# A change to a kernel

A Trainium2 kernel in Tile. Each change is traced through the code before it is run; then its result is given, and at the end why.

## The inputs

From the reference program:

~~~python
D_MODEL = 2048
BATCH = 1
SEQ = 256
DEPTH = 1
HEAD_DIM = 128
N_HEADS_DSA = 8
N_HEADS_MOBA = 8
KV_LATENT = 256
IDX_HEADS = 16
IDX_DIM = 64
DSA_TOPK_MAX = 256
MOBA_BLOCK = 256
MOBA_TOPK_MAX = 3
N_MEM = 256
N_HEADS_MEM = 4
D_FF = -(-8 * D_MODEL // (3 * 256)) * 256
ATTN_Q_BLOCK = 128
MOBA_Q_BLOCK = 64
DSA_WIDTH = N_HEADS_DSA * HEAD_DIM
MOBA_WIDTH = N_HEADS_MOBA * HEAD_DIM
MEM_WIDTH = N_HEADS_MEM * HEAD_DIM
SPLIT_SIZES = (DSA_WIDTH, KV_LATENT, IDX_HEADS * IDX_DIM, IDX_DIM, IDX_HEADS,
               MOBA_WIDTH, MOBA_WIDTH, MOBA_WIDTH, D_MODEL, D_MODEL)
IN_WIDTH = sum(SPLIT_SIZES)
ALPHA = (2.0 * DEPTH) ** 0.25
BETA = (8.0 * DEPTH) ** -0.25
LN_EPS = 1e-5
kernel_name = 'hybrid_dsa_moba_gated_deepnorm'
_drawn_inputs = setup_inputs
def setup_inputs(seed: int = 0) -> dict:
    key = jax.random.key(seed)
    ks = jax.random.split(key, 20)
    f32 = jnp.float32
    def nrm(k, shape, scale):
        return jax.random.normal(k, shape, f32) * scale
    v_off = sum(SPLIT_SIZES[:7])
    col_scale = jnp.ones((IN_WIDTH,), f32).at[v_off:v_off + MOBA_WIDTH].set(BETA)
    kv_scale = jnp.ones((2 * MEM_WIDTH,), f32).at[MEM_WIDTH:].set(BETA)
    return {
        'x': nrm(ks[0], (BATCH, SEQ, D_MODEL), 1.0),
        'mem': nrm(ks[1], (BATCH, N_MEM, D_MODEL), 1.0),
        'w_in': nrm(ks[2], (DEPTH, D_MODEL, IN_WIDTH), D_MODEL ** -0.5) * col_scale,
        'b_gate': nrm(ks[3], (DEPTH, 2, D_MODEL), 0.02),
        'kv_norm_g': 1.0 + nrm(ks[4], (DEPTH, KV_LATENT), 0.02),
        'idx_k_norm_g': 1.0 + nrm(ks[5], (DEPTH, IDX_DIM), 0.02),
        'idx_k_norm_b': nrm(ks[6], (DEPTH, IDX_DIM), 0.02),
        'w_uk': nrm(ks[7], (DEPTH, N_HEADS_DSA, HEAD_DIM, KV_LATENT), HEAD_DIM ** -0.5),
        'w_uv': nrm(ks[8], (DEPTH, N_HEADS_DSA, KV_LATENT, HEAD_DIM), BETA * KV_LATENT ** -0.5),
        'w_o_dsa': nrm(ks[9], (DEPTH, DSA_WIDTH, D_MODEL), BETA * DSA_WIDTH ** -0.5),
        'w_o_moba': nrm(ks[10], (DEPTH, MOBA_WIDTH, D_MODEL), BETA * MOBA_WIDTH ** -0.5),
        'w_out': nrm(ks[11], (DEPTH, D_MODEL, D_MODEL), BETA * D_MODEL ** -0.5),
        'w_q_mem': nrm(ks[12], (DEPTH, D_MODEL, MEM_WIDTH), D_MODEL ** -0.5),
        'w_kv_mem': nrm(ks[13], (DEPTH, D_MODEL, 2 * MEM_WIDTH), D_MODEL ** -0.5) * kv_scale,
        'w_o_mem': nrm(ks[14], (DEPTH, MEM_WIDTH, D_MODEL), BETA * MEM_WIDTH ** -0.5),
        'w_ffn_in': nrm(ks[15], (DEPTH, D_MODEL, 2 * D_FF), BETA * D_MODEL ** -0.5),
        'w_ffn_out': nrm(ks[16], (DEPTH, D_FF, D_MODEL), BETA * D_FF ** -0.5),
        'ln_g': 1.0 + nrm(ks[17], (DEPTH, 3, D_MODEL), 0.02),
        'ln_b': nrm(ks[18], (DEPTH, 3, D_MODEL), 0.02),
    }
def setup_inputs(seed=0):
    import zlib
    import numpy as np
    out = dict(_drawn_inputs(seed))
    spreads = {}
    factors = {'b_gate': 8.0, 'kv_norm_g': 8.0, 'idx_k_norm_g': 8.0, 'idx_k_norm_b': 8.0}
    for name, (base, spread) in spreads.items():
        noise = np.random.default_rng([zlib.crc32(name.encode()), seed]).standard_normal(out[name].shape)
        drawn = base * np.exp(spread * noise) if base else spread * noise
        out[name] = __import__('jax').numpy.asarray(drawn.astype(out[name].dtype))
    for name, factor in factors.items():
        out[name] = (out[name] * factor).astype(out[name].dtype)
    return out
~~~

## The kernel

This version passes the check below.

~~~python
from contextlib import ExitStack
import numpy as np
import concourse.bass as bass
import concourse.tile as tile
from concourse import mybir
from concourse._compat import with_exitstack
from concourse.masks import make_identity
F32 = mybir.dt.float32
F32R = mybir.dt.float32r
AF = mybir.ActivationFunctionType
ALU = mybir.AluOpType
AX = mybir.AxisListType
P = 128
S = 256
NT = S // P
D = 2048
ND = D // P
HD = 128
NH = 8
LAT = 256
IH = 16
IDIM = 64
TOPK = min(256, S // 4)
NMH = 4
DFF = 5632
C_QD, C_KV, C_QI = 0, 1024, 1280
C_KI, C_QM, C_KM, C_VM = 2304, 2384, 3408, 4432
C_GA, C_GB = 5456, 7504
ALPHA = float(2.0 ** 0.25)
EPS = 1e-5
SCALE = float(HD ** -0.5)
BIG = 1e30
TAKEN = -3e38
KC = 2
NTURN = 2
W = 512
class Side:
    def __init__(self):
        self.queue = []
    def add(self, gen):
        self.queue.append(gen)
    def step(self, n=1):
        while n > 0 and self.queue:
            try:
                next(self.queue[0])
                n -= 1
            except StopIteration:
                self.queue.pop(0)
    def finish(self):
        while self.queue:
            self.step(1)
@with_exitstack
def trunk(ctx: ExitStack, tc: tile.TileContext, a, out: bass.AP):
    nc = tc.nc
    const = ctx.enter_context(tc.tile_pool(name="const", bufs=1))
    big = ctx.enter_context(tc.tile_pool(name="big", bufs=16))
    stream = ctx.enter_context(tc.tile_pool(name="stream", bufs=3))
    work = ctx.enter_context(tc.tile_pool(name="work", bufs=2))
    acc = ctx.enter_context(tc.tile_pool(name="acc", bufs=4, space=bass.MemoryType.PSUM))
    aux = ctx.enter_context(tc.tile_pool(name="aux", bufs=4, space=bass.MemoryType.PSUM))
    dram = ctx.enter_context(tc.tile_pool(name="dram", bufs=4, space=bass.MemoryType.DRAM))
    side = Side()
    last = [None]
    later = []
    def flush():
        for g in list(later):
            try:
                next(g)
            except StopIteration:
                later.remove(g)
    count = [0]
    def nm(s):
        count[0] += 1
        return f"{s}_{count[0]}"
    def b8(dtype=F32R):
        return big.tile([P, D], dtype, tag="b8", name=nm("b8"))
    def ps_aux(dtype=F32):
        return aux.tile([P, W], dtype, tag="aux", name=nm("aux"))
    def ps_acc():
        return acc.tile([P, W], F32, tag="acc", name=nm("acc"))
    def stage(dtype=F32):
        return work.tile([P, W], dtype, tag="stage", name=nm("stage"), bufs=4)
    def f(ap):
        return ap.bitcast(F32)
    class Quad:
        def __init__(self, k=4, t=256):
            self.t = b8()
            self.mixed = False
            self.hi = self.t[:, :1024].rearrange("p (k t) -> p k t", k=k)
            self.lo = self.t[:, 1024:].rearrange("p (k t) -> p k t", k=k)
    def split(hi, lo, src, eng=None):
        nc.scalar.activation(hi, src, AF.Copy)
        (eng or nc.vector).tensor_tensor(lo, src, f(hi), op=ALU.subtract)
    ident = const.tile([P, P], F32, name="ident")
    make_identity(nc, ident)
    identr = const.tile([P, P], F32R, name="identr")
    nc.vector.tensor_copy(identr, ident)
    mhalf = const.tile([P, 1], F32, name="mhalf")
    nc.gpsimd.memset(mhalf, -0.5)
    dist, dsel = [], []
    for tt in range(NT):
        k = P * (tt + 1)
        di = const.tile([P, k], F32, name=f"dist{tt}")
        nc.gpsimd.iota(di, pattern=[[-1, k]], base=tt * P, channel_multiplier=1,
                       allow_small_or_imprecise_dtypes=True)
        nc.gpsimd.affine_select(out=di, in_=di, pattern=[[-1, k]], compare_op=ALU.is_ge, fill=BIG,
                                base=tt * P, channel_multiplier=1)
        dist.append(di)
        dsel.append(const.tile([P, k], F32, name=f"dsel{tt}"))
    def row_of(src, n, name):
        t = const.tile([P, n], F32, name=name)
        nc.sync.dma_start(t, src.partition_broadcast(P))
        return t
    def bias_chunk(src):
        t = work.tile([P, W], F32, tag="bias", name=nm("bias"), bufs=3)
        nc.sync.dma_start(t, src.partition_broadcast(P))
        return t
    def rstd(dst, var, scale):
        nc.gpsimd.tensor_scalar(dst, var, scale, EPS, op0=ALU.mult, op1=ALU.add)
        nc.gpsimd.tensor_tensor(dst, dst, mhalf, op=ALU.pow)
    def to_quad(q, tt, src):
        p = ps_aux()
        for i in range(4):
            nc.tensor.transpose(p[:, i * P:(i + 1) * P], src[:, i * P:(i + 1) * P], ident)
        sl = slice(tt * P, (tt + 1) * P)
        pv = p.rearrange("p (k t) -> p k t", k=4)
        split(q.hi[:, :, sl], q.lo[:, :, sl], pv)
    def later_quad(q, tt, src):
        to_quad(q, tt, src)
        yield
    def turn(q, src, mixed=True, step=4):
        q.mixed = mixed
        t = work.tile([P, S // 32, P], F32, tag="turn", name=nm("turn"), bufs=NTURN)
        for i in range(4):
            nc.sync.dma_start(t[32 * i:32 * i + 32], src[:, i * P:(i + 1) * P].rearrange("(t i) c -> i t c", i=32))
        yield
        tr = work.tile([P, 4, S], F32, tag="tr", name=nm("tr"))
        v = t.rearrange("p t (j k) -> p k t j", k=4) if mixed else t.rearrange("p t (k j) -> p k t j", k=4)
        for k in range(0, 4, step):
            ks = slice(k, k + step)
            for i in range(k, k + step):
                nc.vector.transpose(tr[:, i, :], v[:, i])
            nc.scalar.activation(q.hi[:, ks, :], tr[:, ks, :], AF.Copy)
            yield
            nc.vector.tensor_tensor(q.lo[:, ks, :], tr[:, ks, :], f(q.hi[:, ks, :]), op=ALU.subtract)
    def spill():
        return dram.tile([S, W], F32, tag="spill", name=nm("spill"))
    def keep(d, tt, src):
        nc.sync.dma_start(d[tt * P:(tt + 1) * P, :], src)
    def chunk_in(pieces, c, n, held=False, mixed=False, fine=None, eng=None):
        raw = stream.tile([P, KC, W], F32, tag="raw", name=nm("raw"), bufs=4)
        at = 0
        for w in pieces:
            m = w.shape[1]
            if mixed:
                g = c * KC // 4
                rows = w[g * W:(g + 1) * W, :].rearrange("(p k) n -> p k n", k=4)[:, c * KC % 4:c * KC % 4 + KC, :]
            else:
                rows = w[c * KC * P:(c + 1) * KC * P, :].rearrange("(k p) n -> p k n", p=P)
            for k in ([slice(i, i + 1) for i in range(KC)] if fine else [slice(0, KC)]):
                last[0] = nc.sync.dma_start(raw[:, k, at:at + m], rows[:, k, :])
                if fine:
                    next(fine, None)
            at += m
        t = b8() if held else stream.tile([P, D], F32R, tag="hl", name=nm("hl"))
        hi, lo = [t[:, i * KC * W:(i + 1) * KC * W].rearrange("p (k n) -> p k n", k=KC) for i in range(2)]
        for k in ([slice(i, i + 1) for i in range(KC)] if fine else [slice(0, KC)]):
            split(hi[:, k, :n], lo[:, k, :n], raw[:, k, :n], eng)
        return hi, lo
    def chunk_mm(o, act, tt, c, kts, n, w):
        hi, lo = w
        sl = slice(tt * P, (tt + 1) * P)
        for kk in range(KC):
            k = c * KC + kk
            q = act[k // 4]
            xh, xl = q.hi[:, k % 4, sl], q.lo[:, k % 4, sl]
            nc.tensor.matmul(o[:, :n], xh, hi[:, kk, :n], start=k == 0, stop=False)
            nc.tensor.matmul(o[:, :n], xh, lo[:, kk, :n], start=False, stop=False)
            nc.tensor.matmul(o[:, :n], xl, hi[:, kk, :n], start=False, stop=k == kts - 1)
    def product(act, pieces, steps=1, before=None, first=None, seq=0, stream_seq=0, done=None):
        n = sum(w.shape[1] for w in pieces)
        kts = pieces[0].shape[0] // P
        nchunk = kts // KC
        out = [ps_acc() for _ in range(NT)]
        for c in range(nchunk - seq):
            w = chunk_in(pieces, c, n, mixed=act[c * KC // 4].mixed, fine=first if c == 0 else None)
            if first is not None and c == 0:
                for _ in first:
                    pass
            if before is not None:
                before(c)
            for tt in range(NT):
                chunk_mm(out[tt], act, tt, c, kts, n, w)
            flush()
            side.step(steps)
        if seq:
            ws = []
            for i, c in enumerate(range(nchunk - seq, nchunk)):
                ws.append(chunk_in(pieces, c, n, held=i >= stream_seq, mixed=act[c * KC // 4].mixed, eng=nc.gpsimd if i % 4 == 2 else None))
                chunk_mm(out[0], act, 0, c, kts, n, ws[-1])
                side.step(steps)
            done(0, out[0])
            for i, c in enumerate(range(nchunk - seq, nchunk)):
                chunk_mm(out[1], act, 1, c, kts, n, ws[i])
                side.step(steps)
            done(1, out[1])
        elif done is not None:
            for tt in range(NT):
                done(tt, out[tt])
        return out
    def mm3(o, lh, ll, rh, rl, start, stop):
        nc.tensor.matmul(o, lh, rh, start=start, stop=False)
        nc.tensor.matmul(o, lh, rl, start=False, stop=False)
        nc.tensor.matmul(o, ll, rh, start=False, stop=stop)
    x, mem = a["x"][0], a["mem"][0]
    w_in = a["w_in"][0]
    xT = [Quad() for _ in range(4)]
    def load_x(c):
        if c % 2 and c < 6:
            j = (c + 1) // 2
            for _ in turn(xT[j], x[:, j * W:(j + 1) * W]):
                pass
    def first_x():
        raw = stream.tile([P, NT, W], F32, tag="raw", name=nm("raw"), bufs=4)
        for tt in range(NT):
            nc.sync.dma_start(raw[:, tt, :], x[tt * P:(tt + 1) * P, :W])
            yield
            to_quad(xT[0], tt, raw[:, tt, :])
    x0 = first_x()
    next(x0)
    qi = []
    for g in range(2):
        ps = product(xT, [w_in[:, C_QI + g * W:C_QI + (g + 1) * W]], before=load_x if g == 0 else None, first=x0 if g == 0 else None)
        t = b8().rearrange("p (h t) -> p h t", h=8)
        for tt in range(NT):
            sl = slice(tt * P, (tt + 1) * P)
            qs = work.tile([P, 8, 2, IDIM], F32R, tag="tr", name=nm("tr"))
            pv = ps[tt].rearrange("p (h d) -> p h d", h=8)
            split(qs[:, :, 0, :], qs[:, :, 1, :], pv)
            for i in range(2):
                p = ps_aux(F32R)
                for j in range(4):
                    nc.tensor.transpose(p[:, j * P:(j + 1) * P],
                                        qs[:, i * 4 + j, :, :].rearrange("p a b -> p (a b)"), identr)
                pt = f(p).rearrange("p (h t) -> p h t", h=4)
                nc.scalar.activation(t[:, i * 4:i * 4 + 4, sl], pt, AF.Copy)
        qi.append(t)
    kvg = row_of(a["kv_norm_g"][0], LAT, "kvg")
    kig = row_of(a["idx_k_norm_g"][0], IDIM, "kig")
    kib = row_of(a["idx_k_norm_b"][0], IDIM, "kib")
    widx = const.tile([P, NT, IH], F32, name="widx")
    ckv = [stage()[:, :LAT] for _ in range(NT)]
    ckT = const.tile([P, 2, 2, S], F32R, name="ckT")
    kiA = const.tile([P, S], F32R, name="kiA")
    kiB = const.tile([P, S], F32R, name="kiB")
    ukT, uv = [], []
    def latent_weights():
        raw = b8(F32)
        nc.sync.dma_start(raw.rearrange("p (h c) -> p h c", h=NH), a["w_uk"][0].rearrange("h d c -> d h c"))
        rawv = b8(F32)
        for cc in range(2):
            nc.sync.dma_start(rawv[:, cc * 1024:(cc + 1) * 1024].rearrange("p (h d) -> p h d", h=NH),
                              a["w_uv"][0][:, cc * P:(cc + 1) * P, :].rearrange("h c d -> c h d"))
        yield
        for cc in range(2):
            q = b8()
            for g in range(2):
                p = ps_aux()
                for i in range(4):
                    h = g * 4 + i
                    nc.tensor.transpose(p[:, i * P:(i + 1) * P],
                                        raw[:, h * LAT + cc * P:h * LAT + (cc + 1) * P], ident)
                split(q[:, g * W:(g + 1) * W], q[:, 1024 + g * W:1024 + (g + 1) * W], p)
                yield
            ukT.append(q)
        for cc in range(2):
            q = b8()
            split(q[:, :1024], q[:, 1024:], rawv[:, cc * 1024:(cc + 1) * 1024])
            uv.append(q)
            yield
    side.add(latent_weights())
    ps = product(xT, [w_in[:, C_KV:C_QI], w_in[:, C_KI:C_QM]])
    for tt in range(NT):
        sl = slice(tt * P, (tt + 1) * P)
        p = ps[tt]
        junk = stage()
        ssq = work.tile([P, 1], F32, tag="ssq", name=nm("ssq"))
        nc.scalar.activation(junk[:, :LAT], p[:, :LAT], AF.Square, accum_out=ssq)
        r = work.tile([P, 1], F32, tag="rst", name=nm("rst"))
        rstd(r, ssq, 1.0 / LAT)
        nc.vector.scalar_tensor_tensor(ckv[tt], p[:, :LAT], r, kvg, op0=ALU.mult, op1=ALU.mult)
        st = work.tile([P, 6], F32, tag="st1", name=nm("st1"))
        mv = work.tile([P, 2], F32, tag="mv1", name=nm("mv1"))
        nc.vector.bn_stats(st, p[:, LAT:LAT + IDIM])
        nc.vector.bn_aggr(mv, st)
        r2 = work.tile([P, 1], F32, tag="rst2", name=nm("rst2"))
        rstd(r2, mv[:, 1:2], 1.0)
        kn = work.tile([P, IDIM], F32, tag="kn", name=nm("kn"))
        nc.vector.tensor_scalar(kn, p[:, LAT:LAT + IDIM], mv[:, 0:1], r2, op0=ALU.subtract, op1=ALU.mult)
        nc.vector.tensor_tensor(kn, kn, kig, op=ALU.mult)
        nc.vector.tensor_tensor(kn, kn, kib, op=ALU.add)
        nc.scalar.activation(widx[:, tt, :], p[:, LAT + IDIM:LAT + IDIM + IH], AF.Copy, scale=float(IH ** -0.5))
        ks = work.tile([P, 2, 2, IDIM], F32R, tag="ks", name=nm("ks"), bufs=1)
        nc.vector.tensor_copy(ks[:, 0, 0, :], kn)
        nc.vector.tensor_tensor(ks[:, 0, 1, :], kn, f(ks[:, 0, 0, :]), op=ALU.subtract)
        nc.vector.tensor_copy(ks[:, 1, 1, :], f(ks[:, 0, 0, :]))
        nc.vector.tensor_copy(ks[:, 1, 0, :], f(ks[:, 0, 1, :]))
        pk = ps_aux(F32R)
        for i in range(2):
            nc.tensor.transpose(pk[:, i * P:(i + 1) * P], ks[:, i, :, :].rearrange("p a b -> p (a b)"), identr)
        nc.vector.tensor_copy(kiA[:, sl], f(pk[:, 0:P]))
        nc.vector.tensor_copy(kiB[:, sl], f(pk[:, P:2 * P]))
        pc = ps_aux()
        for cc in range(2):
            nc.tensor.transpose(pc[:, cc * P:(cc + 1) * P], ckv[tt][:, cc * P:(cc + 1) * P], ident)
        split(ckT[:, 0, :, sl], ckT[:, 1, :, sl], pc[:, :2 * P].rearrange("p (c t) -> p c t", c=2))
    khT, vh = [], []
    def latent_heads():
        for g in range(2):
            q = Quad()
            for i in range(2):
                p = ps_aux()
                for j in range(2):
                    h = g * 4 + i * 2 + j
                    for cc in range(2):
                        w = ukT[cc]
                        mm3(p[:, j * S:(j + 1) * S], w[:, h * P:(h + 1) * P], w[:, 1024 + h * P:1024 + (h + 1) * P],
                            ckT[:, 0, cc, :], ckT[:, 1, cc, :], cc == 0, cc == 1)
                pv = p.rearrange("p (k t) -> p k t", k=2)
                split(q.hi[:, 2 * i:2 * i + 2, :], q.lo[:, 2 * i:2 * i + 2, :], pv)
                yield
            khT.append(q)
        for g in range(2):
            q = Quad(k=2)
            for kt in range(NT):
                sl = slice(kt * P, (kt + 1) * P)
                p = ps_aux()
                for cc in range(2):
                    w = uv[cc]
                    mm3(p, ckT[:, 0, cc, sl], ckT[:, 1, cc, sl], w[:, g * W:(g + 1) * W],
                        w[:, 1024 + g * W:1024 + (g + 1) * W], cc == 0, cc == 1)
                split(q.hi[:, kt, :], q.lo[:, kt, :], p)
                yield
            vh.append(q)
    side.add(latent_heads())
    def heads(act, col, wsrc, steps=1, near=False):
        ps = product(act, [wsrc[:, col:col + W]], steps)
        q = Quad()
        d = None if near else spill()
        for tt in range(NT):
            s = stage()
            if near:
                nc.scalar.activation(s, ps[tt], AF.Copy)
                later.append(later_quad(q, tt, s))
            else:
                nc.scalar.activation(s.rearrange("p (a h j) -> p a h j", a=4, h=4),
                                     ps[tt].rearrange("p (h a j) -> p a h j", a=4, h=4), AF.Copy)
                keep(d, tt, s)
        if not near:
            later.append(turn(q, d, False))
        return q
    def attention(q, kT, v, bias, slopes, oT, causal):
        width = 384 if causal else 512
        PT = [b8()[:, :4 * width].rearrange("p (h t) -> p h t", h=4) for _ in range(2)]
        ss = []
        for tt in range(NT):
            sl = slice(tt * P, (tt + 1) * P)
            nk = P * (tt + 1) if causal else S
            per = W // nk
            s = work.tile([P, 4, S], F32, tag="s", name=nm("s"))[:, :, :nk]
            mx = work.tile([P, 4], F32, tag="mx", name=nm("mx"), bufs=4)
            sm = work.tile([P, 4], F32, tag="sm", name=nm("sm"), bufs=4)
            ss.append((s, mx, sm, nk))
            for b in range(4 // per):
                p = ps_aux()
                for j in range(per):
                    h = b * per + j
                    mm3(p[:, j * nk:(j + 1) * nk], q.hi[:, h, sl], q.lo[:, h, sl],
                        kT.hi[:, h, :nk], kT.lo[:, h, :nk], True, True)
                if bias is not None:
                    for j in range(per):
                        h = b * per + j
                        nc.vector.scalar_tensor_tensor(s[:, h, :], bias[tt], -slopes[h] / SCALE,
                                                       p[:, j * nk:(j + 1) * nk], op0=ALU.mult, op1=ALU.add)
                else:
                    nc.scalar.activation(s[:, b * per:(b + 1) * per, :],
                                         p.rearrange("p (h k) -> p h k", h=per), AF.Copy)
                yield
        for s, mx, sm, nk in ss:
            nc.vector.tensor_reduce(mx, s, axis=AX.X, op=ALU.max)
            nc.gpsimd.tensor_scalar(mx, mx, -SCALE, None, op0=ALU.mult)
        yield
        for s, mx, sm, nk in ss:
            for h in range(4):
                nc.scalar.activation(s[:, h, :], s[:, h, :], AF.Exp, bias=mx[:, h:h + 1], scale=SCALE,
                                     accum_out=sm[:, h:h + 1])
            nc.vector.reciprocal(sm, sm)
            yield
            for h in range(4):
                nc.vector.tensor_scalar(s[:, h, :], s[:, h, :], sm[:, h:h + 1], None, op0=ALU.mult)
        yield
        yield
        for tt, (s, mx, sm, nk) in enumerate(ss):
            nkt = nk // P
            for b in range(nkt):
                p = ps_aux()
                hs = 4 // nkt
                for j in range(hs):
                    for kt in range(nkt):
                        o = (j * nkt + kt) * P
                        nc.tensor.transpose(p[:, o:o + P], s[:, b * hs + j, kt * P:(kt + 1) * P], ident)
                if causal:
                    at = 0 if tt == 0 else P
                    pv = p.rearrange("p (h t) -> p h t", h=hs)
                    dst = [x[:, b * hs:(b + 1) * hs, at:at + nk] for x in PT]
                    split(dst[0], dst[1], pv)
                else:
                    for kt in range(nkt):
                        pv = p.rearrange("p (h k t) -> p h k t", h=hs, k=nkt)[:, :, kt, :]
                        dst = [x[:, b * hs:(b + 1) * hs, kt * S + tt * P:kt * S + (tt + 1) * P] for x in PT]
                        split(dst[0], dst[1], pv)
                yield
        while not v:
            yield
        v = v[0]
        for b in range(2):
            p = ps_aux()
            for j in range(2):
                h = b * 2 + j
                o = p[:, j * S:(j + 1) * S]
                hs = slice(h * HD, (h + 1) * HD)
                vv = [(v.hi[:, kt, hs], v.lo[:, kt, hs]) for kt in range(NT)]
                mm3(o, vv[0][0], vv[0][1], PT[0][:, h, 0:S], PT[1][:, h, 0:S], True, False)
                if causal:
                    mm3(o[:, P:], vv[1][0], vv[1][1], PT[0][:, h, S:], PT[1][:, h, S:], False, True)
                else:
                    mm3(o, vv[1][0], vv[1][1], PT[0][:, h, S:], PT[1][:, h, S:], False, True)
            split(oT.hi[:, 2 * b:2 * b + 2, :], oT.lo[:, 2 * b:2 * b + 2, :], p.rearrange("p (h t) -> p h t", h=2))
            yield
    SLOPES = [2.0 ** (-8.0 * (i + 1) / NH) for i in range(NH)]
    qd = [None, None]
    oTa = [None, None]
    def dsa():
        for tt in range(NT):
            nk = P * (tt + 1)
            per = W // nk
            sl = slice(tt * P, (tt + 1) * P)
            sc = work.tile([P, S], F32, tag="score", name=nm("score"), bufs=1)[:, :nk]
            for b in range(IH // per):
                p = ps_aux()
                for j in range(per):
                    h = b * per + j
                    lhsT = qi[h // 8][:, h % 8, sl]
                    o = p[:, j * nk:(j + 1) * nk]
                    nc.tensor.matmul(o, lhsT, kiA[:, :nk], start=True, stop=False)
                    nc.tensor.matmul(o, lhsT, kiB[:, :nk], start=False, stop=True)
                r = stage()
                nc.scalar.activation(r, p, AF.Relu, scale=float(IDIM ** -0.5))
                for j in range(per):
                    h = b * per + j
                    w = widx[:, tt, h:h + 1]
                    rj = r[:, j * nk:(j + 1) * nk]
                    if h == 0:
                        nc.vector.tensor_scalar(sc, rj, w, None, op0=ALU.mult)
                    else:
                        nc.vector.scalar_tensor_tensor(sc, rj, w, sc, op0=ALU.mult, op1=ALU.add)
                yield
            nc.gpsimd.affine_select(out=sc, in_=sc, pattern=[[-1, nk]], compare_op=ALU.is_ge, fill=-BIG,
                                    base=tt * P, channel_multiplier=1)
            m8 = work.tile([P, 8], F32, tag="m8", name=nm("m8"))
            for _ in range(TOPK // 8):
                nc.vector.max(m8, sc)
                nc.vector.match_replace(sc, m8, sc, TAKEN)
                yield
            nc.vector.tensor_scalar(sc, sc, -2e38, BIG, op0=ALU.is_gt, op1=ALU.mult)
            nc.vector.tensor_tensor(dsel[tt], sc, dist[tt], op=ALU.max)
            yield
        for g in range(2):
            oTa[g] = Quad()
            yield from attention(qd[g], khT[g], [vh[g]], dsel, SLOPES[4 * g:4 * g + 4], oTa[g], True)
    for g in range(2):
        qd[g] = heads(xT, C_QD + g * W, w_in)
    side.finish()
    side.add(dsa())
    ma = [b8(F32) for _ in range(NT)]
    for j in range(4):
        bias = bias_chunk(a["b_gate"][0][0, j * W:(j + 1) * W])
        ps = product(xT, [w_in[:, C_GA + j * W:C_GA + (j + 1) * W]], 2)
        for tt in range(NT):
            nc.vector.tensor_tensor(ma[tt][:, j * W:(j + 1) * W], ps[tt], bias, op=ALU.add)
    oTb = [None, None]
    def moba(g, q, k, v):
        oTb[g] = Quad()
        yield from attention(q, k, [v], dist, SLOPES[4 * g:4 * g + 4], oTb[g], True)
    def values(act, col, wsrc, steps=1):
        ps = product(act, [wsrc[:, col:col + W]], steps)
        q = Quad(k=2)
        for tt in range(NT):
            split(q.hi[:, tt, :], q.lo[:, tt, :], ps[tt])
        return q
    for g in range(2):
        qm = heads(xT, C_QM + g * W, w_in, 2)
        km = heads(xT, C_KM + g * W, w_in, 2)
        vm = values(xT, C_VM + g * W, w_in, 2)
        side.add(moba(g, qm, km, vm))
        if g == 0:
            pass
    while oTa[1] is None or any(gen.__name__ == "dsa" for gen in side.queue):
        side.step(1)
    for tt in range(NT):
        nc.scalar.activation(ma[tt], ma[tt], AF.Sigmoid)
    for j in range(4):
        cs = slice(j * W, (j + 1) * W)
        ps = product(oTa, [a["w_o_dsa"][0][:, cs]], 2)
        for tt in range(NT):
            nc.vector.tensor_tensor(ma[tt][:, cs], ma[tt][:, cs], ps[tt], op=ALU.mult)
    mT = []
    for j in range(4):
        cs = slice(j * W, (j + 1) * W)
        bias = bias_chunk(a["b_gate"][0][1, cs])
        pg = product(xT, [w_in[:, C_GB + j * W:C_GB + (j + 1) * W]], 2)
        gb = []
        for tt in range(NT):
            g = stage()
            nc.vector.tensor_tensor(g, pg[tt], bias, op=ALU.add)
            gb.append(g)
        side.finish()
        for g in gb:
            nc.scalar.activation(g, g, AF.Sigmoid)
        ps = product(oTb, [a["w_o_moba"][0][:, cs]], 2)
        q = Quad()
        d = spill()
        for tt in range(NT):
            g = gb[tt]
            nc.vector.tensor_tensor(g, g, ps[tt], op=ALU.mult)
            nc.vector.tensor_tensor(g, g, ma[tt][:, cs], op=ALU.add)
            keep(d, tt, g)
        later.append(turn(q, d))
        q.mixed = True
        mT.append(q)
    tok = []
    def load_row(dst, src):
        for i in range(2):
            cs = slice(i * D // 2, (i + 1) * D // 2)
            with tc.issue_after(last[0].ins):
                nc.sync.dma_start(dst[:, cs], src[:, cs])
            yield
            yield
    def load_tok():
        for tt in range(NT):
            tok.append(b8(F32))
            yield from load_row(tok[tt], x[tt * P:(tt + 1) * P, :])
    class Norm:
        def __init__(self, i):
            self.i = i
            self.rows = []
            self.stats = [work.tile([P, 4, 6], F32, tag="lnst", name=nm("lnst")) for _ in range(NT)]
            self.quads = None
        def load(self):
            for src in (a["ln_g"], a["ln_b"]):
                self.rows.append(b8(F32))
                yield from load_row(self.rows[-1], src[0][self.i].partition_broadcast(P))
        def add(self, tt, j, p):
            cs = slice(j * W, (j + 1) * W)
            nc.vector.scalar_tensor_tensor(tok[tt][:, cs], tok[tt][:, cs], ALPHA, p, op0=ALU.mult, op1=ALU.add)
            nc.vector.bn_stats(self.stats[tt][:, j, :], tok[tt][:, cs])
        def scales(self, tt):
            mv = work.tile([P, 2], F32, tag="lnmv", name=nm("lnmv"))
            nc.vector.bn_aggr(mv, self.stats[tt])
            r = work.tile([P, 1], F32, tag="lnr", name=nm("lnr"))
            rstd(r, mv[:, 1:2], 1.0)
            m = work.tile([P, 1], F32, tag="lnm", name=nm("lnm"))
            nc.vector.tensor_scalar(m, mv[:, 0:1], r, -1.0, op0=ALU.mult, op1=ALU.mult)
            return r, m
        def block(self, tt, j, sc):
            cs = slice(j * W, (j + 1) * W)
            t = tok[tt][:, cs]
            nc.scalar.activation(t, t, AF.Identity, bias=sc[1], scale=sc[0])
            nc.vector.tensor_tensor(t, t, self.rows[0][:, cs], op=ALU.mult)
            eng = nc.vector if self.i > 0 and j % 2 else nc.gpsimd
            eng.tensor_tensor(t, t, self.rows[1][:, cs], op=ALU.add)
        def run(self, tts, lag):
            if self.quads is None:
                self.quads = [Quad() for _ in range(4)]
            sc = {tt: self.scales(tt) for tt in tts}
            todo = [(tt, j) for j in range(4) for tt in tts]
            for i in range(len(todo) + lag):
                if i < len(todo):
                    tt, j = todo[i]
                    self.block(tt, j, sc[tt])
                if i >= lag:
                    tt, j = todo[i - lag]
                    to_quad(self.quads[j], tt, tok[tt][:, j * W:(j + 1) * W])
                yield
        def finish(self, tt):
            mv = work.tile([P, 2], F32, tag="lnmv", name=nm("lnmv"))
            nc.vector.bn_aggr(mv, self.stats[tt])
            r = work.tile([P, 1], F32, tag="lnr", name=nm("lnr"))
            rstd(r, mv[:, 1:2], 1.0)
            m = work.tile([P, 1], F32, tag="lnm", name=nm("lnm"))
            nc.vector.tensor_scalar(m, mv[:, 0:1], r, -1.0, op0=ALU.mult, op1=ALU.mult)
            for j in range(4):
                cs = slice(j * W, (j + 1) * W)
                t = tok[tt][:, cs]
                if j == 0:
                    nc.vector.tensor_scalar(t, t, mv[:, 0:1], r, op0=ALU.subtract, op1=ALU.mult)
                else:
                    nc.scalar.activation(t, t, AF.Identity, bias=m, scale=r)
            for j in range(4):
                cs = slice(j * W, (j + 1) * W)
                t = tok[tt][:, cs]
                nc.vector.tensor_tensor(t, t, self.rows[0][:, cs], op=ALU.mult)
                eng = nc.vector if j % 2 else nc.gpsimd
                eng.tensor_tensor(t, t, self.rows[1][:, cs], op=ALU.add)
                nc.sync.dma_start(out[0, tt * P:(tt + 1) * P, cs], t)
    mem_quads = []
    def load_mem():
        for j in range(4):
            q = Quad()
            with tc.issue_after(last[0].ins):
                g = turn(q, mem[:, j * W:(j + 1) * W])
                next(g)
            mem_quads.append(q)
            yield
            for _ in g:
                yield
            yield
    n1 = Norm(0)
    side.add(load_tok())
    side.add(n1.load())
    for j in range(4):
        cs = slice(j * W, (j + 1) * W)
        ps = product(mT, [a["w_out"][0][:, cs]])
        for tt in range(NT):
            n1.add(tt, j, ps[tt])
        if j == 1:
            side.add(load_mem())
    side.finish()
    w_kv = a["w_kv_mem"][0]
    side.add(n1.run(range(NT), 6))
    side.step(2)
    kc = heads(mem_quads, 0, w_kv, 2)
    side.finish()
    x1T = n1.quads
    n2 = Norm(1)
    side.add(n2.load())
    qc = heads(x1T, 0, a["w_q_mem"][0], near=True)
    oTc = Quad()
    vcs = []
    side.add(attention(qc, kc, vcs, None, None, oTc, False))
    vcs.append(values(mem_quads, NMH * HD, w_kv, 2))
    wo = a["w_o_mem"][0]
    ws = {}
    def wo_chunk(j, c):
        if (j, c) not in ws:
            ws[j, c] = chunk_in([wo[:, j * W:(j + 1) * W]], c, W, held=True, eng=nc.gpsimd if c else None)
        return ws[j, c]
    for i in range(2):
        wo_chunk(i // 2, i % 2)
    side.finish()
    for tt in range(NT):
        for j in range(4):
            p = ps_acc()
            kts = NMH * HD // P
            for c in range(kts // KC):
                chunk_mm(p, [oTc], tt, c, kts, W, wo_chunk(j, c))
            n2.add(tt, j, p)
            side.step(2)
        side.finish()
        side.add(n2.run([tt], 4))
        side.step(1)
    x2T = n2.quads
    hT = []
    wf = a["w_ffn_in"][0]
    for j in range(DFF // W):
        gs = []
        def gate(tt, p):
            g = stage()
            nc.scalar.activation(g, p, AF.Silu)
            gs.append(g)
        if j == 0:
            product(x2T, [wf[:, j * W:(j + 1) * W]], seq=8, stream_seq=3, done=gate)
            side.finish()
        else:
            product(x2T, [wf[:, j * W:(j + 1) * W]], done=gate)
        pu = product(x2T, [wf[:, DFF + j * W:DFF + (j + 1) * W]])
        q = Quad()
        d = spill()
        for tt in range(NT):
            nc.vector.tensor_tensor(gs[tt], gs[tt], pu[tt], op=ALU.mult)
            keep(d, tt, gs[tt])
        later.append(turn(q, d))
        q.mixed = True
        hT.append(q)
    n3 = Norm(2)
    side.add(n3.load())
    for j in range(4):
        def finish(tt, p):
            n3.add(tt, j, p)
            if j == 3:
                n3.finish(tt)
        product(hT, [a["w_ffn_out"][0][:, j * W:(j + 1) * W]], seq=8 if j == 3 else 0, stream_seq=3, done=finish)
_INS = ["x", "mem", "w_in", "b_gate", "kv_norm_g", "idx_k_norm_g", "idx_k_norm_b", "w_uk", "w_uv", "w_o_dsa",
        "w_o_moba", "w_out", "w_q_mem", "w_kv_mem", "w_o_mem", "w_ffn_in", "w_ffn_out", "ln_g", "ln_b"]
def program(shapes):
    import concourse.bacc as bacc
    nc = bacc.Bacc("TRN2", target_bir_lowering=False, num_devices=1, dynamic_dma_scratch_size=2048)
    a = {n: nc.dram_tensor(f"in_{n}", s, F32, kind="ExternalInput").ap() for n, s in shapes.items()}
    out = nc.dram_tensor("out_0", (1, S, D), F32, kind="ExternalOutput").ap()
    with tile.TileContext(nc, schedule_with_timeline_sim=True) as tc:
        trunk(tc, a, out)
    return nc
def kernel(**inputs):
    from concourse.bass_utils import run_bass_kernel_spmd
    arrays = {n: np.ascontiguousarray(inputs[n]) for n in _INS}
    nc = program({n: v.shape for n, v in arrays.items()})
    r = run_bass_kernel_spmd(nc, [{f"in_{n}": v for n, v in arrays.items()}], core_ids=[0])
    return r.results[0]["out_0"]
~~~

## The check

Each version is built for the chip and then run in the instruction-level simulator with its race detector on. The run must end, and the outputs must be finite and agree with the reference within bounds. A version can fail by a data race, a semaphore race, a deadlock, NaN or inf, wrong values, a read of memory that it has not written, or a refusal by the build. The simulator fills memory that was never written with NaN and refuses most reads of bytes that still belong to an earlier tile. Tile gives a tile its slot at its first write; tiles of one tag take their slots in the order in which the code first writes them, while other ready work may be reordered; a deadlock over slots is found when the kernel is built.

## Change 1, to the kernel above

~~~diff
--- before.py
+++ after.py
@@ -53,7 +53,7 @@
 def trunk(ctx: ExitStack, tc: tile.TileContext, a, out: bass.AP):
     nc = tc.nc
     const = ctx.enter_context(tc.tile_pool(name="const", bufs=1))
-    big = ctx.enter_context(tc.tile_pool(name="big", bufs=16))
+    big = ctx.enter_context(tc.tile_pool(name="big", bufs=13))
     stream = ctx.enter_context(tc.tile_pool(name="stream", bufs=3))
     work = ctx.enter_context(tc.tile_pool(name="work", bufs=2))
     acc = ctx.enter_context(tc.tile_pool(name="acc", bufs=4, space=bass.MemoryType.PSUM))
@@ -148,7 +148,7 @@
     def keep(d, tt, src):
         nc.sync.dma_start(d[tt * P:(tt + 1) * P, :], src)
     def chunk_in(pieces, c, n, held=False, mixed=False, fine=None, eng=None):
-        raw = stream.tile([P, KC, W], F32, tag="raw", name=nm("raw"), bufs=4)
+        raw = stream.tile([P, KC, W], F32, tag="raw", name=nm("raw"), bufs=8)
         at = 0
         for w in pieces:
             m = w.shape[1]
@@ -162,7 +162,7 @@
                 if fine:
                     next(fine, None)
             at += m
-        t = b8() if held else stream.tile([P, D], F32R, tag="hl", name=nm("hl"))
+        t = b8() if held else stream.tile([P, D], F32R, tag="hl", name=nm("hl"), bufs=4)
         hi, lo = [t[:, i * KC * W:(i + 1) * KC * W].rearrange("p (k n) -> p k n", k=KC) for i in range(2)]
         for k in ([slice(i, i + 1) for i in range(KC)] if fine else [slice(0, KC)]):
             split(hi[:, k, :n], lo[:, k, :n], raw[:, k, :n], eng)
@@ -221,7 +221,7 @@
             for _ in turn(xT[j], x[:, j * W:(j + 1) * W]):
                 pass
     def first_x():
-        raw = stream.tile([P, NT, W], F32, tag="raw", name=nm("raw"), bufs=4)
+        raw = stream.tile([P, NT, W], F32, tag="raw", name=nm("raw"), bufs=8)
         for tt in range(NT):
             nc.sync.dma_start(raw[:, tt, :], x[tt * P:(tt + 1) * P, :W])
             yield
@@ -653,7 +653,7 @@
     ws = {}
     def wo_chunk(j, c):
         if (j, c) not in ws:
-            ws[j, c] = chunk_in([wo[:, j * W:(j + 1) * W]], c, W, held=True, eng=nc.gpsimd if c else None)
+            ws[j, c] = chunk_in([wo[:, j * W:(j + 1) * W]], c, W, held=True, eng=nc.gpsimd if 0 else None)
         return ws[j, c]
     for i in range(2):
         wo_chunk(i // 2, i % 2)
~~~

### Trace

1. The diff, in order.
 - Pool `big`: `bufs=16` becomes 13; it serves tag `b8`, 8 KiB a slot per partition.
 - `chunk_in` tag `raw`: 4 to 8 slots of 4 KiB.
 - Tag `hl`: 3 to 4 slots of 8 KiB.
 - `first_x` tag `raw`: 4 to 8, the same tag.
 - `wo_chunk`: `eng=nc.gpsimd if 0 else None`, so the low-part subtract runs on VectorE.

2. Space: `big` falls by 3 × 8192 = 24576 bytes, `raw` grows by 4 × 4096 = 16384, `hl` by 8192. The net is 0 bytes, so no new space refusal follows.

3. `raw` and `hl`: does a larger count break a reuse? Both `raw` sites say 8. In `chunk_in` each `raw` tile is filled by DMA and then read by `split`, each `hl` tile is written by `split` and then read by matmuls, and Tile's semaphores order the reuse. More slots only relax waits.

4. `wo_chunk`: the operands are the SBUF views `lo`, `raw` and `f(hi)`. With `eng` None, `(eng or nc.vector).tensor_tensor` is the form `split` already takes for c = 0. Two SBUF inputs, both starting at partition 0, avoid the different-quadrant hang in the Trainium skill's VectorE page. Closed.

5. `b8` with 13 slots, early part. xT 4, qi 2, raw and rawv 2, ukT 2 make 10; uv follows as raw dies, with a peak of 11. `latent_heads` peaks at 12. After it: xT 4, qi 2, khT 2, vh 2, qd 2 = 12. `ma[0]` is the 13th and `ma[1]` the 14th, when only 16 `dsa` steps have been emitted. Does that lock? `qi[0]` is last read in the tt=1 score block b=3, emitted in the next GA product. That block needs aux PSUM and stage tiles, not `ma[1]`, and the next product has two free acc slots. Other ready work may move ahead, so `qi[0]` is freed and `ma[1]` gets its slot.

6. Middle part. First DSA attention: xT 4, ma 2, vh 2, khT 1, qd 1, PT 2, oTa 1 = 13. Second MoBA attention: xT 4, ma 2, oTa 2, oTb 1, vm 1, PT 2, oTb 1 = 13. The w_out phase: mT 4, tok 2, rows 2, mem 4 = 12. During `qc`: tok 2, mem 4, x1T 4, kc 1, rows 2 = 13. Memory output: tok 2, rows 2, oTc 1, ws 8 = 13; `n2.quads[0]` is first written at i=4, after ws of j=0 and j=1 have had their tt=1 reads. FFN j=0: tok 2, rows 2, x2T 4, held 5 = 13. All fit.

7. FFN-in loop: 5632 / 512 = 11 trips, each appending one Quad to `hT`. With tok 2 and x2T 4, hT0 to hT6 reach 13. hT7 must wait for x2T, last read at j=10. Can j=10 be reached? A blocked turn holds `tr` (2 slots) and then `turn` (2 slots), enough for hT7 to hT10 to stall there; stage tiles are freed once their spill DMA has read them. The gate and up products need none of the blocked quads. x2T can therefore be freed, and hT7, hT8, hT9 take three of its slots: tok 2 + hT 10 = 12 live.

8. FFN-out, j=0. hT10's `turn` is still in `later`, and `side` holds `n3.load()`. In `product`, chunk 0 runs `flush()`, which only issues the DMAs into `t` and yields. Then `side.step(steps)` reaches `self.rows.append(b8(F32))` and `nc.sync.dma_start(dst[:, cs], src[:, cs])`: rows[0] is first written, the 13th tile. Chunk 1's `flush()` writes `q.hi` of hT10, the 14th.

9. Which of the 13 holders can be freed before hT10? tok[0] and tok[1] are read by `n3.add` and then `n3.finish`. rows[0] is read in `n3.finish`, at j=3. hT0 to hT9 are stationary operands in all four j; hT0's last read is j=3. Could j=3 run early? The j=0 accumulators need chunks 20 and 21, `act[10]`, which is hT10, before `done` reads and frees them. j=1 takes the other two acc slots and also needs hT10. j=2 must then wait for an acc slot. No matmul of j=3 can start, so no holder is released.

10. Could hT10 go before rows[0]? Tiles of one tag are first written in code order, and step 8 puts rows[0] first. At 16 slots the same point needs tok 2 + hT 11 + rows 2 = 15 and fits.

11. Weighing: the only fault is the cycle in which hT10's slot waits on a holder, the holder on j=3, j=3 on acc slots, and those on hT10. It holds on every schedule, and slots are assigned at build. The forecast is a slot deadlock in the final FFN product.

Verdict before the run: it deadlocks (chance of passing: 3 in 100).

### Result

The version deadlocked.

~~~text
DeadlockException: Deadlock detected!
Tile b8_1359_9390 (needed by I-9446, InstActivation from kernel.py::143) is waiting for a slot of tag 'b8' of pool 'big' (bufs=13); all of that tag's slots are held by b8_1023_7006, b8_1065_7304, b8_1107_7602, b8_1149_7900, b8_1191_8198, b8_1233_8496, b8_1275_8794, b8_1317_9092, b8_1368_9422, b8_667_4559, b8_677_4637, b8_939_6410, b8_981_6708.
Tile hl_1462_10180 (needed by I-10181, InstActivation from kernel.py::92) is waiting for a slot of tag 'hl' of pool 'stream' (bufs=4); all of that tag's slots are held by hl_1410_9760, hl_1412_9777, hl_1456_10140, hl_1458_10157.
Tile raw_1477_10314 (needed by I-10315, InstDMACopy from kernel.py::161) is waiting for a slot of tag 'raw' of pool 'stream' (bufs=8); all of that tag's slots are held by raw_1461_10178, raw_1463_10195, raw_1465_10212, raw_1467_10229, raw_1469_10246, raw_1471_10263, raw_1473_10280, raw_1475_10297.
If the tiles on a line above must be live at the same time, raise bufs= for their tag or give some of them another tag.
  line 716, in kernel: nc = program({n: v.shape for n, v in arrays.items()})
  line 710, in program: with tile.TileContext(nc, schedule_with_timeline_sim=True) as tc:
~~~

## Trying a fix

Step 8 found it, with steps 9 and 10: `b8_1359_9390` is hT10, `b8_1368_9422` is rows[0], `b8_667_4559` and `b8_677_4637` are tok; ten hT quads complete `bufs=13`. The repair must put rows[0] behind hT10 in code order, since 13 slots hold tok plus eleven quads.

~~~diff
--- before.py
+++ after.py
@@ -694,6 +694,7 @@
         hT.append(q)
     n3 = Norm(2)
-    side.add(n3.load())
     for j in range(4):
+        if j == 1:
+            side.add(n3.load())
         def finish(tt, p):
             n3.add(tt, j, p)
~~~

At j=0 `flush()` writes hT10 as the 13th tile; the rows, traced from j=1, wait until j=3 releases hT0 and hT1, and `n3.finish` reads them only later. The tightest point is the held chunks of j=3: tok 2, rows 2, held 5 and hT7 to hT10 make 13, exactly full. The 22 steps of j=1 exhaust the loader. Space is unchanged. A count missed in the final product is the main risk, and it looks small. Chance of passing: 90 in 100.

The patched version passed the check.

The run confirms that 13 slots suffice once rows[0] follows hT10; it was not run on a chip. The patch cures the fault for the check and keeps every line of the change. It gives up loading the rows during j=0 to j=2, as they wait for hT0 and hT1. "The repair must put rows[0] behind hT10" is too strict: a 14th slot (2 + 11 + 1 = 14), or another tag for the rows, would also break the cycle, given space.

## Why change 1 failed

The rule comes with the check: tiles of one tag are first written in code order, so a tile written ahead of a delayed one keeps its slot while that one waits. A cycle closes when every holder is released only by work that needs the waiting tile. Before the change 16 slots protected these lines: `tok` 2, hT 11 and rows 2 make 15, so both rows and hT10 fitted together.

On a chip. The build stops while the instructions are being ordered, so no program exists and nothing reaches a chip.

The trace in hindsight. Steps 8 to 10 decided it and hold: row 0 takes the 13th slot before hT10, and every holder lasts until j=3. The result bears out step 7, since hT7 to hT9 did get slots, and settles the doubts over `ma[1]` and the middle phases in steps 5 and 6, as the build got past them. Step 9 stops j=2 at an `acc` slot. By the spacing of the names, the message likely shows its first chunk already stopped for an `hl` slot, which step 9 did not mention. The patched version passed with `bufs=13`, so the order of first writes was what closed the cycle at that count.

To carry over. When a pool's `bufs` is cut, count the live tiles of the tag at every phase including the last, in order of first write, and count tiles that a side generator writes ahead of a delayed one. If every holder is freed only by work that needs the waiting tile, the build deadlocks.
